# Adaptively normalised trunk: state-space layer, GLU, squared-ReLU MLPs and attention

A Trainium2 kernel in Tile, and a series of changes to it. Each change is traced through the code, then its result is given.

`ssm` handles the state-space layer in four units `ft` of eight groups for each half `s`; for each unit it builds `pp`, `q` and `bz` from powers of the state matrix, a block-local kernel `mt` by `ssm_k` and `ssm_k_copy`, and the carried state by `ssm_d` and `ssm_scan`. TensorE does transposes and products into the four-slot PSUM tags `mm` and `aux`, ScalarE evacuates and applies the table functions, VectorE and GpSimd do the elementwise work, and the Sync queue loads. SBUF tiles share tagged slots (`W`, `hid`, `sg`, `rstd`, `sqs`, `uz0` to `uz3`, `h0` to `h7`), and a slot passes to the next tile of its tag once every access to the old one has ended. Semaphores come from tracked reads and writes in code order; `after` adds manual edges. The GLU, MLPs and attention then stream weights split into a rounded part and a remainder, `wh` and `wl`.

## The inputs

The reference program's inputs, by name, type and shape:

~~~text
x: float32 [1, 512, 1024]
c: float32 [1, 1024]
ln_g: float32 [2, 2, 1024]
ada_w: float32 [2, 2, 1024, 3072]
ada_b: float32 [2, 2, 3072]
ssm_lam_re: float32 [1, 64, 64]
ssm_lam_im: float32 [1, 64, 64]
ssm_log_dt: float32 [1, 64]
ssm_b_re: float32 [1, 64, 64, 16]
ssm_b_im: float32 [1, 64, 64, 16]
ssm_c_re: float32 [1, 64, 16, 64]
ssm_c_im: float32 [1, 64, 16, 64]
ssm_d: float32 [1, 1024]
ssm_w_glu: float32 [1, 1024, 2048]
kv_g: float32 [1024]
kv_ada_w: float32 [1024, 2048]
kv_ada_b: float32 [2048]
w_kv: float32 [1024, 6144]
attn_w_q: float32 [1, 1024, 3072]
attn_w_o: float32 [1, 1024, 1024]
mlp_w1: float32 [2, 1024, 4096]
mlp_w2: float32 [2, 4096, 1024]
final_g: float32 [1024]
~~~

## The kernel

This version passes the check below. Parts that the changes do not touch are left out, as marked.

~~~python
import math
from contextlib import ExitStack, contextmanager
import concourse.bass as bass
import concourse.tile as tile
from concourse import mybir
from concourse._compat import with_exitstack
F32 = mybir.dt.float32
F32R = mybir.dt.float32r
AF = mybir.ActivationFunctionType
ALU = mybir.AluOpType
P = 128
D = 1024
KT = D // P
T = 512
FF = 4 * D
L = 8
NC = T // L
GI = 32
EPS = 1e-6
MAGIC = 1.5 * 2.0 ** 23
TWO_PI_1 = 6.28125
TWO_PI_2 = 0.0019350051879882812
# ... lines 23 to 25 left out
TWO_PI = 6.283185
NEG = -1e30
C_ID = 0
C_ONE = 128
C_SWAP = 256
C_DK = 384
C_SG = 416
C_REP = 418
C_MSK = 546
C_BLK = 562
C_MOD = 566
C_IOTA = 598
C_N = 662
HALF = [slice(0, T // 2), slice(T // 2, T)]
M_W = [64 * (qb + 1) + (256 if qb else 128) for qb in range(4)]
# ... lines 41 to 74 left out
class Trunk:
    def __init__(self, ctx, tc, a, out):
        self.tc, self.nc, self.a, self.out = tc, tc.nc, a, out
        self.dbg = {}
        self.sb = ctx.enter_context(tc.tile_pool(name="sb", bufs=1))
        self.ps = ctx.enter_context(tc.tile_pool(name="ps", bufs=1, space=bass.MemoryType.PSUM))
        self.dram = ctx.enter_context(tc.tile_pool(name="dr", bufs=1, space=bass.MemoryType.DRAM))
        self.n = 0
    def t(self, shape, tag, bufs=1, dt=F32):
        self.n += 1
        return self.sb.tile(shape, dt, name=f"{tag}_{self.n}", tag=tag, bufs=bufs)
    def w(self, shape, dt=F32):
        return self.t(shape, "W", 13, dt)
    def hid(self, shape, dt=F32):
        return self.t(shape, "hid", 4, dt)
    def mm_ps(self):
        self.n += 1
        return self.ps.tile([P, 512], F32, name=f"mm{self.n}", tag="mm", bufs=4)
    def aux_ps(self):
        self.n += 1
        return self.ps.tile([P, 512], F32, name=f"aux{self.n}", tag="aux", bufs=4)
    def setup(self):
# ... lines 97 to 115 left out
        nc.vector.tensor_tensor(self.cs, pt[:, 0:KT], ex, ALU.mult)
        self.cb = self.t([P, KT, 32], "aacc")
        nc.gpsimd.tensor_copy(self.cb, self.cs.unsqueeze(2).broadcast_to([P, KT, 32]))
    def vectors_load(self):
        nc, a = self.nc, self.a
        rows = [("ln_g", a["ln_g"].rearrange("l n (k p) -> (l n k) p", p=P), 32),
                ("kv_g", a["kv_g"].rearrange("(k p) -> k p", p=P), 8),
                ("final_g", a["final_g"].rearrange("(k p) -> k p", p=P), 8),
                ("kv_b", a["kv_ada_b"].rearrange("(k p) -> k p", p=P), 16),
                ("ada_b", a["ada_b"].rearrange("l n (k p) -> (l n k) p", p=P), 96)]
        self.vec_rows = []
        for gi, grp in enumerate((rows[:4], rows[4:])):
            n = sum(r[2] for r in grp)
            nat = self.t([n, P], f"vnat{gi}")
            o = 0
            for _, ap, m in grp:
                nc.sync.dma_start(nat[o:o + m], ap)
                o += m
            self.vec_rows.append((grp, n, nat))
    def vectors(self):
        nc = self.nc
        self.vec = {}
        for gi, (grp, n, nat) in enumerate(self.vec_rows):
            pt = self.aux_ps()
            nc.tensor.transpose(pt[:, 0:n], nat, self.ident[0:n, 0:n])
            col = self.t([P, n], f"vcol{gi}")
            nc.scalar.copy(col, pt[:, 0:n])
            o = 0
            for name, _, m in grp:
                self.vec[name] = col[:, o:o + m]
                o += m
    def load_x(self):
        nc, a = self.nc, self.a
        xn = [self.hid([P, 4, 512]) for _ in range(2)]
        xv = a["x"][0].rearrange("(c i l) (s f) -> i s c l f", i=2, l=4, s=2)
        for i in range(2):
            for s in range(2):
                nc.sync.dma_start(xn[i][s * 64:(s + 1) * 64], xv[i, s])
        self.x_nat = xn
        self.h = [self.t([P, T], f"h{k}") for k in range(KT)]
    def norm_x(self):
        nc = self.nc
        xn = self.x_nat
        ss = self.t([P, L], "ss")
        junk = self.t([P, 512], "sqs")
        for l in range(L):
            nc.scalar.activation(junk, xn[l // 4][:, l % 4], AF.Square, accum_out=ss[:, l:l + 1])
        pt = self.aux_ps()
        nc.tensor.matmul(pt[:, 0:L], self.swap, ss, start=True, stop=True)
        self.rs = self.t([P, L], "rs")
        nc.scalar.activation(self.rs, pt[:, 0:L], AF.Sqrt, bias=self.eps, scale=1.0 / D)
        self.xg = [None] * 2
    def scale_x(self, hf):
        self.xg[hf] = self.w([P, 16, L, 16])
        for l in range(L):
            self.nc.scalar.activation(self.xg[hf][:, :, l], self.x_nat[l // 4][:, l % 4, hf * 256:(hf + 1) * 256]
                                      .rearrange("p (g c) -> p g c", c=16), AF.Identity, scale=self.rs[:, l:l + 1])
    def transpose_x(self, fts):
        nc = self.nc
        for ft in fts:
            for hb in range(2):
                pt = self.mm_ps().rearrange("p (r s c) -> p r s c", r=4, s=2)
                for r in range(4):
                    nc.tensor.transpose(pt[:, r], self.x_nat[hb][:, r, ft * P:(ft + 1) * P], self.ident)
                for s in range(2):
                    hv = self.h[ft + 4 * s].rearrange("p (c l) -> p l c", l=L)
                    nc.scalar.copy(hv[:, hb * 4:hb * 4 + 4], pt[:, :, s, :])
    def skip(self):
        nc = self.nc
        pt = self.aux_ps()
        nc.tensor.transpose(pt[0:32, 0:64], self.dn.rearrange("g e c -> g (e c)"), self.ident[0:64, 0:64])
        self.dT = self.t([32, 64], "dT")
        nc.scalar.copy(self.dT, pt[0:32, 0:64])
    def spread_vectors(self):
        nc = self.nc
        m = self.t([P, 3, KT], "ada0")
        nc.scalar.copy(m[:, 0:2].rearrange("p i k -> p (i k)"), self.vec["ada_b"][:, 0:16])
        nc.scalar.copy(m[:, 2], self.vec["ln_g"][:, 0:8])
        po = self.aux_ps()
        for j in range(8):
            nc.tensor.matmul(po[0:32, j * 24:(j + 1) * 24], self.cst[:, C_ID + j * 16:C_ID + (j + 2) * 16],
                             m.rearrange("p i k -> p (i k)"), start=True, stop=True)
        self.spread = self.t([32, 3, 4, 2, 8], "lam")
        for i in range(3):
            nc.scalar.copy(self.spread[:, i].rearrange("p f s j -> p j s f"),
                                  po[0:32, 0:192].rearrange("p (j i s f) -> p i j s f", i=3, j=8, s=2)[:, i])
    def ada_load(self, fts, tags):
        nc = self.nc
        w = self.a["ada_w"][0, 0].rearrange("(k p) (i s n) -> p k i s n", p=P, i=3, s=2)[:, :, 0:2, :,
                                                                                    fts[0] * P:(fts[-1] + 1) * P]
        n = len(fts) * P
        kk = 4 if n == P else 1
        tiles = []
        for j in range(KT // kk):
            if tags[j] is None:
                t = self.w([P, kk, 2, 2, n])
            else:
                t = self.t([P, kk, 2, 2, n], f"uz{tags[j]}")
            for k in range(kk):
                nc.sync.dma_start(t[:, k], w[:, j * kk + k])
                tiles.append(t[:, k])
        return tiles
    def ada_dot(self, pa, tiles, ks):
        nc = self.nc
        n = tiles[0].shape[-1]
        for k in ks:
            for j in range(4):
                nc.tensor.matmul(pa[j * 32:(j + 1) * 32, 0:n], self.cb[:, k], tiles[k][:, j // 2, j % 2],
                                 start=(k == 0), stop=(k == KT - 1), tile_position=(0, j * 32))
    def ada_first(self, fts, pa):
        nc = self.nc
        nf = len(fts)
        ng = nf * 8
        msk = self.cst[:, C_MSK:C_MSK + 16].unsqueeze(1).broadcast_to([P, ng, 16])
        sel = self.t([P, ng, 16], "vnat1" if nf == 1 else "sqs")
        nc.vector.tensor_tensor(sel, pa[:, 0:ng * 16].rearrange("p (g c) -> p g c", c=16), msk, ALU.mult)
        red = self.t([P, ng], f"red{nf}")
        nc.vector.tensor_reduce(red, sel, mybir.AxisListType.X, ALU.add)
        rep = self.cst[:, C_REP:C_REP + P]
        pm = self.aux_ps()
        sp = self.spread[:, :, fts[0]:fts[-1] + 1].rearrange("p i f s j -> p i (f s j)")
        for i in range(3):
            nc.tensor.matmul(pm[:, i * ng * 2:(i + 1) * ng * 2], rep[0:32], sp[:, i], start=(i == 0), stop=False)
        blk = self.cst[:, C_BLK:C_BLK + 4].rearrange("p (i s) -> p i s", i=2)
        rb = self.t([P, 2, nf, 2, 8], f"redb{nf}")
        for i in range(2):
            nc.vector.tensor_tensor(rb[:, i], red.rearrange("p (f g) -> p f g", f=nf).unsqueeze(2)
                                    .broadcast_to([P, nf, 2, 8]),
                                    blk[:, i].unsqueeze(1).unsqueeze(3).broadcast_to([P, nf, 2, 8]), ALU.mult)
        nc.tensor.matmul(pm[:, 0:ng * 4], rep, rb.rearrange("p i f s g -> p (i f s g)"), start=False, stop=True)
        m = self.t([P, 3, nf, 2, 8], f"mod{nf}")
        for i, ft in enumerate(fts):
            self.mod[ft] = m[:, :, i]
        def finish():
            nc.vector.tensor_copy(m.rearrange("p i f s g -> p (i f s g)"), pm[:, 0:ng * 6])
            nc.vector.scalar_tensor_tensor(m[:, 1], m[:, 1], 1.0, m[:, 2], ALU.add, ALU.mult)
        return finish
    def ssm_in_tr(self, ft):
        nc = self.nc
        self.unit[ft] = self.unit[ft] or {}
        self.unit[ft]["ups"] = []
        xg = self.xg[ft // 2]
        for hb in range(2):
            pt = self.mm_ps().rearrange("p (g x) -> p g x", g=4)
            for j in range(4):
                g = ft % 2 * 8 + hb * 4 + j
                nc.tensor.transpose(pt[:, j], xg[:, g].rearrange("p l c -> p (l c)"), self.ident)
            self.unit[ft]["ups"].append(pt)
    def ssm_in(self, ft, hbs):
        nc = self.nc
        u = self.unit[ft]
        ut = u["uu"][:, 0]
        for hb in hbs:
            pt = u["ups"][hb]
            if hb and ft > 1:
                for j in range(4):
                    for s in range(2):
                        sh, g = [self.mod[ft][:, i, s, 4 + j:5 + j] for i in range(2)]
                        cs = slice(s * NC, (s + 1) * NC)
                        nc.scalar.activation(ut[:, 4 + j, cs], pt[:, j, cs], AF.Identity, scale=g, bias=sh)
                continue
            sh, g = [self.mod[ft][:, i, :, hb * 4:hb * 4 + 4].rearrange("p s g -> p g s")
                     .unsqueeze(3).broadcast_to([P, 4, 2, NC]) for i in range(2)]
            uv = ut[:, hb * 4:hb * 4 + 4].rearrange("p g (s c) -> p g s c", s=2)
            nc.vector.tensor_tensor(uv, pt.rearrange("p g (s c) -> p g s c", s=2), g, ALU.mult)
            nc.vector.tensor_tensor(uv, uv, sh, ALU.add)
    def cmul(self, eng, outr, outi, ar, ai, br, bi, t1, t2):
        eng.tensor_tensor(outr, ar, br, ALU.mult)
        eng.tensor_tensor(t1, ai, bi, ALU.mult)
        eng.tensor_tensor(outi, ar, bi, ALU.mult)
        eng.tensor_tensor(t2, ai, br, ALU.mult)
        eng.tensor_tensor(outr, outr, t1, ALU.subtract)
        eng.tensor_tensor(outi, outi, t2, ALU.add)
    def pinned(self, *only):
        @contextmanager
        def cm():
            start = self.here()
            yield
            self.pin(start, *only)
        return cm()
    def here(self):
        return len(self.nc.cur_bb.bb.instructions)
# ... lines 298 to 307 left out
    def ssm_params(self):
        nc, a = self.nc, self.a
        v = nc.vector
        G = 64
# ... lines 312 to 340 left out
        def two(y):
            return y.unsqueeze(1).broadcast_to([G, 2, G])
# ... lines 343 to 398 left out
    def ssm_powers(self):
        nc = self.nc
        v = nc.vector
        pool = nc.gpsimd
        G = 64
        q, qx = self.q, self.qx
        pt = self.aux_ps().rearrange("p (i g) -> p i g", g=G)
        for i in range(6):
            nc.tensor.transpose(pt[:, i], q[:, i].rearrange("g s n -> g (s n)"), self.ident[0:G, 0:G])
        pw = self.w([P, 4, 8, G])
        pwr, pwi, pcr, pci = [pw[:, i] for i in range(4)]
        t1, t2, t3, t4 = [qx[:, 16 + 4 * i:20 + 4 * i] for i in range(4)]
        v.tensor_copy(pwr[:, 0], pt[:, 0])
        v.tensor_copy(pwi[:, 0], pt[:, 1])
        pc0 = pw[:, 0:2, 7]
        v.tensor_copy(pc0, pt[:, 4:6])
        rq = self.t([P, 2, GI], "rq")
        for s in range(2):
            rows = slice(s * 64, s * 64 + 64)
            v.tensor_copy(rq[rows], pt[rows, 2:4, s * GI:(s + 1) * GI])
        self.y8, self.r8 = rq[:, 0], rq[:, 1]
        self.cmul(v, pcr[:, 7], pci[:, 7], pc0[:, 0], pc0[:, 1], pwr[:, 0], pwi[:, 0], t3[:, 0], t4[:, 0])
        n = 1
        while n < 8:
            br = pwr[:, n - 1:n].broadcast_to([P, n, G])
            bi = pwi[:, n - 1:n].broadcast_to([P, n, G])
            lo, hi = slice(8 - 2 * n, 8 - n), slice(8 - n, 8)
            self.cmul(v, pcr[:, lo], pci[:, lo], pcr[:, hi], pci[:, hi], br, bi, t3[:, 0:n], t4[:, 0:n])
            m = min(n, 7 - n)
            self.cmul(pool, pwr[:, n:n + m], pwi[:, n:n + m], pwr[:, 0:m], pwi[:, 0:m], br[:, 0:m], bi[:, 0:m],
                      t1[:, 0:m], t2[:, 0:m])
            n *= 2
        self.pw = (pwr, pwi, pcr, pci, pc0[:, 0], pc0[:, 1])
    def ssm_turns(self):
        v = self.nc.vector
        er = self.hid([P, GI, NC])
        ei = self.hid([P, GI, NC])
        self.rot = (er, ei)
        c = self.cst[:, C_IOTA:C_IOTA + NC].unsqueeze(1).broadcast_to([P, GI, NC])
        v.tensor_tensor(er, c, self.y8.unsqueeze(2).broadcast_to([P, GI, NC]), ALU.mult)
        v.tensor_scalar(ei, er, MAGIC, None, ALU.add)
        v.scalar_tensor_tensor(er, ei, MAGIC, er, ALU.subtract, ALU.subtract)
    def ssm_rotation(self):
        act = self.nc.scalar.activation
        er, ei = self.rot
        act(ei, er, AF.Sin, scale=-TWO_PI)
        act(er, er, AF.Abs)
        act(er, er, AF.Sin, scale=-TWO_PI, bias=self.half_pi)
    def pw4(self, i, ft, s, n):
        g = s * GI + ft * 8
        return self.pw[i][:, 0:n, g:g + 8].rearrange("p l g -> p g l").unsqueeze(3).broadcast_to([P, 8, n, 16])
    def ch4(self, x, i, ft, s, n):
        g = s * GI + ft * 8
        return x[:, i, g:g + 8].unsqueeze(2).broadcast_to([P, 8, n, 16])
    def ssm_p_tiles(self, ft):
        u = self.unit[ft] = self.unit[ft] or {}
        u["pp"] = self.w([P, 16, 8, 16])
        u["zs"] = self.w([P, 4, 8, NC])
    def ssm_p(self, ft, s, eng, eng2=None):
        u = self.unit[ft]
        tz = u["zs"][:, 2 * s:2 * s + 2].rearrange("p i g c -> p (i g c)").rearrange("p (g l c) -> p g l c", g=8, c=16)
        for eng, g in ((eng, slice(0, 5)), (eng2, slice(5, 8))) if eng2 else ((eng, slice(0, 8)),):
            pp, tp = u["pp"][:, s * 8 + g.start:s * 8 + g.stop], tz[:, g]
            pr, pi, b1, b2 = [x[:, g] for x in (self.pw4(2, ft, s, 8), self.pw4(3, ft, s, 8),
                                               self.ch4(self.bT, 0, ft, s, 8), self.ch4(self.bT, 1, ft, s, 8))]
            eng.tensor_tensor(pp, pr, b1, ALU.mult)
            eng.tensor_tensor(tp, pi, b2, ALU.mult)
            eng.tensor_tensor(pp, pp, tp, ALU.add)
    def ssm_p_tr(self, ft, s):
        nc = self.nc
        u = self.unit[ft]
        if s == 0:
            u["pT"] = self.w([P, 16, P])
        for hb in (2 * s, 2 * s + 1):
            pt = self.aux_ps().rearrange("p (g x) -> p g x", g=4)
            for j in range(4):
                nc.tensor.transpose(pt[:, j], u["pp"][:, hb * 4 + j].rearrange("p l c -> p (l c)"), self.ident)
            nc.scalar.copy(u["pT"][:, hb * 4:hb * 4 + 4], pt)
    def ssm_q(self, ft, eng):
        nc = self.nc
        u = self.unit[ft] = self.unit[ft] or {}
        u["uu"] = (self.w if ft < 2 else self.hid)([P, 2, 8, P])
        q = u["q"] = self.t([P, 16, 8, 16], f"uz{(ft + 1) % 4}")
        fl = u["uu"][:, 1].rearrange("p g x -> p (g x)")
        for s in range(2):
            g = s * GI + ft * 8
            g8 = slice(s * 8, s * 8 + 8)
            nc.scalar.copy(q[:, g8, 0], self.cT[:, 0, g:g + 8])
            qs = q[:, g8, 1:8]
            tq = fl[:, 0:896].rearrange("p (g l c) -> p g l c", g=8, c=16)
            eng.tensor_tensor(qs, self.pw4(0, ft, s, 7), self.ch4(self.cT, 0, ft, s, 7), ALU.mult)
            eng.tensor_tensor(tq, self.pw4(1, ft, s, 7), self.ch4(self.cT, 1, ft, s, 7), ALU.mult)
            eng.tensor_tensor(qs, qs, tq, ALU.subtract)
        bz = u["bz"] = self.bz[ft % 2]
        for s in range(2):
            g = s * GI + ft * 8
            g8 = slice(s * 8, s * 8 + 8)
            b8 = bz[:, 0:512].rearrange("p (g x) -> p g x", x=32)[:, g8, 16:32]
            tb = fl[:, 896:1024].rearrange("p (g c) -> p g c", c=16)
            c0 = [self.pw[4 + i][:, g:g + 8].unsqueeze(2).broadcast_to([P, 8, 16]) for i in range(2)]
            eng.tensor_tensor(b8, c0[0], self.bT[:, 0, g:g + 8], ALU.mult)
            eng.tensor_tensor(tb, c0[1], self.bT[:, 1, g:g + 8], ALU.mult)
            eng.tensor_tensor(b8, b8, tb, ALU.add)
        dk = u["dk"] = self.t([32, 16, 32], "rstd", 2)
        for s in range(2):
            g = s * GI + ft * 8
            eng.tensor_tensor(dk[:, s * 8:s * 8 + 8], self.dT[:, g:g + 8].unsqueeze(2).broadcast_to([32, 8, 32]),
                              self.cst[0:32, C_DK:C_DK + 32].unsqueeze(1).broadcast_to([32, 8, 32]), ALU.mult)
    def ssm_k(self, ft):
        nc = self.nc
        u = self.unit[ft]
        bz, q, dk = u["bz"], u["q"], u["dk"]
        pk = self.aux_ps().rearrange("p (j x) -> p j x", j=4)
        for j in range(4):
            for i in range(3):
                for q_ in range(4):
                    g = j * 4 + q_
                    o = pk[q_ * 32:(q_ + 1) * 32, j]
                    if i == 0:
                        nc.tensor.matmul(o, bz[:, 32 * g + 16:32 * g + 48], q[:, g, 0:8].rearrange("p l c -> p (l c)"),
                                         start=True, stop=False)
                    elif i == 1:
                        nc.tensor.matmul(o[:, 16:], bz[:, 32 * g:32 * g + 32], q[:, g, 0:7].rearrange("p l c -> p (l c)"),
                                         start=False, stop=False)
                    else:
                        nc.tensor.matmul(o[:, 0:32], self.ident[0:32, 0:32], dk[:, g],
                                         start=False, stop=True, tile_position=(0, q_ * 32))
        u["pk"] = pk
    def ssm_k_copy(self, ft, rows=range(4)):
        nc = self.nc
        u = self.unit[ft]
        pk = u["pk"]
        mt = u["mt"] = self.mt[ft % 2]
        for a_ in rows:
            z0 = 2 * a_ * 16
            ar = slice(a_ * 32, (a_ + 1) * 32)
            for q_ in range(4):
                i = nc.scalar.copy(mt[ar, q_, :, z0:], pk[q_ * 32:(q_ + 1) * 32, :, 0:P - z0])
        self.act_mark = i.ins
    def ssm_rt(self, ft):
        nc = self.nc
        rt = self.unit[ft]["rt"] = self.t([P, 8, NC], "sqs")
        nc.scalar.copy(rt[:, :, 1:], self.r8[:, ft * 8:ft * 8 + 8].unsqueeze(2).broadcast_to([P, 8, NC - 1]))
        nc.gpsimd.memset(rt[:, :, 0], 0.0)
    def ssm_d(self, ft):
        nc = self.nc
        u = self.unit[ft]
        ut, pT = u["uu"][:, 0], u["pT"]
        pd = u["d"] = []
        for i in range(2):
            d = self.mm_ps().rearrange("p (g c) -> p g c", g=8)
            for gi in range(8):
                for s in range(2):
                    nc.tensor.matmul(d[s * 64:(s + 1) * 64, gi], pT[:, s * 8 + gi, i * 64:(i + 1) * 64],
                                     ut[:, gi, s * 64:(s + 1) * 64], start=True, stop=True)
            pd.append(d)
    def ssm_scan(self, ft, eng):
        nc = self.nc
        v = nc.vector
        u = self.unit[ft]
        gs = slice(ft * 8, ft * 8 + 8)
        er, ei = [x[:, gs] for x in self.rot]
        rt = u["rt"]
        dr, di = u["d"]
        zr, zi, wr, wi = [u["zs"][:, i] for i in range(4)]
        tm = self.t([P, 8, NC], "sg", 2)
        v.tensor_tensor(zr, dr, er, ALU.mult)
        v.tensor_tensor(zi, dr, ei, ALU.mult)
        v.tensor_tensor(tm, di, ei, ALU.mult)
        tn = self.t([P, 8, NC], "sg", 2)
        v.tensor_tensor(tn, di, er, ALU.mult)
        v.tensor_tensor(zr, zr, tm, ALU.add)
        v.tensor_tensor(zi, tn, zi, ALU.subtract)
        fl = "p g c -> p (g c)"
        for z, w in ((zr, wr), (zi, wi)):
            v.tensor_tensor_scan(w.rearrange(fl), rt.rearrange(fl), z.rearrange(fl), 0.0, ALU.mult, ALU.add)
        S = u["S"] = u["zs"][:, 0:2].rearrange("p i g c -> p (i g c)").rearrange("p (g s c) -> p g s c", s=2, c=NC)
        v.memset(S[:, :, :, 0], 0.0)
        n = NC - 1
        wr, wi, er, ei = [x[:, :, 0:n] for x in (wr, wi, er, ei)]
        for i, (a1, b1, op) in enumerate(((er, ei, ALU.subtract), (ei, er, ALU.add))):
            e = eng[i]
            ta, tb = [self.t([P, 8, NC], "sg" if e is v else "rstd", 2)[:, :, 0:n] for _ in range(2)]
            e.tensor_tensor(ta, wr, a1, ALU.mult)
            e.tensor_tensor(tb, wi, b1, ALU.mult)
            for s in range(2):
                rows = slice(s * 64, s * 64 + 64)
                self.mark = v.tensor_tensor(S[i * 64:i * 64 + 64, :, s, 1:], ta[rows], tb[rows], op).ins
    def ssm_out(self, ft):
        nc = self.nc
        u = self.unit[ft]
        ut, S, q, mt = u["uu"][:, 0], u["S"], u["q"], u["mt"]
        y = u["zs"][:, 2:4].rearrange("p i g c -> p (i g c)").rearrange("p (l g c) -> p l g c", l=L, c=16)
        for hb in range(2):
            py = self.aux_ps().rearrange("p (g x) -> p g x", g=4)
            for jj in range(4):
                gi = hb * 4 + jj
                for s in range(2):
                    g = s * 8 + gi
                    nc.tensor.matmul(py[s * 64:(s + 1) * 64, jj], ut[:, gi, s * 64:(s + 1) * 64],
                                     mt[:, g % 4, g // 4], start=True, stop=False)
                for s in range(2):
                    g = s * 8 + gi
                    nc.tensor.matmul(py[s * 64:(s + 1) * 64, jj], S[:, gi, s],
                                     q[:, g].rearrange("p l c -> p (l c)"), start=False, stop=True)
            nc.scalar.copy(y[:, :, hb * 4:hb * 4 + 4], py.rearrange("p g (l c) -> p l g c", l=L))
        u["y"] = y
    def ssm_out_tr(self, ft):
        nc = self.nc
        y = self.unit[ft]["y"]
        eng = nc.gpsimd if ft in (1, 2) else nc.vector
        zz = self.unit[ft]["uu"][:, 1].rearrange("p g x -> p (g x)")
        z = [zz[:, s * T:(s + 1) * T] for s in range(2)]
        for hb in range(2):
            pt = self.aux_ps().rearrange("p (r s c) -> p r s c", r=4, s=2)
            for r in range(4):
                nc.tensor.transpose(pt[:, r], y[:, hb * 4 + r].rearrange("p g c -> p (g c)"), self.ident)
            for s in range(2):
                zv = z[s].rearrange("p (c l) -> p l c", l=L)
                nc.scalar.activation(zv[:, hb * 4:hb * 4 + 4], pt[:, :, s, :], AF.Gelu_apprx_tanh)
        uz = self.t([P, 4, T], f"uz{(ft + 1) % 4}", dt=F32R)
        for s in range(2):
            nc.scalar.copy(uz[:, 2 * s], z[s])
            self.z[ft + 4 * s] = (uz[:, 2 * s], uz[:, 2 * s + 1])
        def finish():
            for s in range(2):
                eng.tensor_tensor(uz[:, 2 * s + 1], z[s], uz[:, 2 * s].bitcast(F32), ALU.subtract)
        return finish
    def next_weights(self, depth=2):
        self.prefetch(depth + 1)
        return self.ready.pop(0)
    def prefetch(self, n, pool=()):
        while self.stream and len(self.ready) < n:
            p = pool[len(self.ready)] if pool else None
            self.ready.append(self.weights(self.stream.pop(0), p))
    def weight_stream(self):
        a = self.a
        w = a["ssm_w_glu"][0]
        s = [[w[:, ob * P:(ob + 1) * P], w[:, D + ob * P:D + (ob + 1) * P]] for ob in range(KT)]
        for layer in range(2):
            w1, w2 = a["mlp_w1"][layer], a["mlp_w2"][layer]
            for q in range(4):
                s += [[w1[:, q * D + c * 256:q * D + c * 256 + 256]] for c in range(4)]
                s += [[w2[q * D:(q + 1) * D, c * 256:c * 256 + 256]] for c in range(4)]
            if layer == 0:
                wk, wq, wo = a["w_kv"], a["attn_w_q"][0], a["attn_w_o"][0]
                for pair in range(KT):
                    if pair % 2 == 0:
                        s += [[wk[:, 3 * D + b * D + pair * P:3 * D + b * D + pair * P + 256]] for b in range(3)]
                    s += [[w_[:, b * D + pair * P:b * D + pair * P + P] for w_ in (wk, wq)] for b in range(3)]
                s += [[wo[:, c * 256:c * 256 + 256]] for c in range(4)]
        return s
    def weights(self, aps, pool=None):
        nc = self.nc
        raw = self.w([P, KT, 256])
        o = 0
        for ap in aps:
            n = ap.shape[1]
            nc.sync.dma_start(raw[:, :, o:o + n], ap.rearrange("(k p) n -> p k n", p=P))
            o += n
        wh = self.w([P, KT, 256], F32R)
        wl = self.w([P, KT, 256], F32R)
        for i in range(4 if pool is not None else 2):
            ks = slice(i, KT, 4) if pool is not None else slice(i * 4, i * 4 + 4)
            first = pool and i < pool
            h = (nc.gpsimd.tensor_copy if first else nc.scalar.copy)(wh[:, ks], raw[:, ks])
            eng = nc.gpsimd if first else nc.vector
            j = eng.tensor_tensor(wl[:, ks], raw[:, ks], wh[:, ks].bitcast(F32), ALU.subtract)
            if pool is not None and not first:
                self.after(h.ins, self.act_mark)
                self.after(j.ins, self.mark)
        return wh, wl
    def linear(self, w, u, outs, order=range(KT)):
        for i, o in enumerate(outs):
            for _ in self.linear_steps([x[:, :, i * P:(i + 1) * P] for x in w], u, o, order):
                pass
    def linear_steps(self, w, u, o, order=range(KT), stop=True, start=True):
        nc = self.nc
        wh, wl = w
        for k in order:
            uh, ul = u[k]
            nc.tensor.matmul(o, wh[:, k], uh, start=(start and k == order[0]), stop=False)
            nc.tensor.matmul(o, wh[:, k], ul, start=False, stop=False)
            self.pe_mark = nc.tensor.matmul(o, wl[:, k], uh, start=False, stop=(stop and k == order[-1])).ins
            yield
    def side(self, n):
        ends, self.ends = self.ends, []
        for end in ends:
            end()
        for _ in range(min(n, len(self.jobs))):
            self.ends.append(self.jobs.pop(0)())
    def side_rest(self):
        while self.jobs or self.ends:
            self.side(1)
    def after(self, i, j):
        self.tc.add_manual_dep(
            i, j.name, mybir.DependencyInfo(mybir.DependencyClass.NoSync, mybir.DependencyReason.DATA), reason="order")
    def h_add(self, k, src, gate, stats, cs=slice(0, T)):
        nc = self.nc
        self.mark = nc.vector.scalar_tensor_tensor(self.h[k][:, cs], src[:, cs], gate[:, k:k + 1], self.h[k][:, cs],
                                                   ALU.mult, ALU.add).ins
        if stats:
            self.square(k, cs)
    def square(self, k, cs):
        nc = self.nc
        if k == KT - 1:
            self.sq_last = self.t([P, T // 2], "aacc")
            nc.scalar.activation(self.sq_last, self.h[k][:, cs], AF.Square)
            return
        if k == 0:
            self.sq = self.t([P, T], "sqs")
        t = self.t([P, T], "sg", 2) if k else self.sq
        nc.scalar.activation(t[:, cs], self.h[k][:, cs], AF.Square)
        if k:
# ... lines 713 to 725 left out
    def pair(self, wt):
        return [[x[:, :, j * P:(j + 1) * P] for x in wt] for j in range(2)]
    def pump(self):
        if self.pending:
            self.pending.pop(0)()
    def pumped(self):
        while self.pending:
            self.pump()
        self.pin(self.pin_start, self.nc.tensor)
    def glu(self, gate):
        nc = self.nc
        u = [self.z[k] for k in range(KT)]
        def post(ob, ps, sg, cs=slice(0, T)):
            nc.vector.tensor_tensor(sg[:, cs], ps[:, cs], sg[:, cs], ALU.mult)
            self.h_add(ob, sg, gate, True, cs)
        def sigmoid(pg, tag="sg"):
            sg = self.t([P, T], tag, 2)
            nc.scalar.activation(sg, pg, AF.Sigmoid)
            return sg
# ... lines 745 to 779 left out
        def spread():
            for tb in range(2):
                nc.tensor.matmul(pa[:, tb * P:(tb + 1) * P], r[:, tb:tb + 1].broadcast_to([P, P]), self.ident,
                                 start=True, stop=True)
        return [columns] if self.columns_only else [columns, spread]
    def gain(self, g, scale, tag):
        o = self.t([P, KT], tag)
        self.nc.vector.scalar_tensor_tensor(o, scale, 1.0, g, ALU.add, ALU.mult)
        return o
    def u_parts(self, tiles):
        return [(tiles[k % 4][:, k // 4 * 2], tiles[k % 4][:, k // 4 * 2 + 1]) for k in range(KT)]
    def modulate(self, g, shift, u, half, share=False):
# ... lines 792 to 810 left out
    def some(self, steps, n=99):
        for _ in range(n):
            next(steps, None)
    def uz_tiles(self):
        return [self.t([P, 4, T], f"uz{k}", dt=F32R) for k in range(4)]
    def hid_tiles(self):
        return [self.hid([P, 4, T], F32R) for _ in range(4)]
# ... lines 818 to 824 left out
            def act(f, ps):
                rl = self.t([P, T], "sg", 2)
                nc.scalar.activation(rl, ps, AF.Relu)
                nc.scalar.activation(hu[f][0], rl, AF.Square)
                nc.vector.tensor_tensor(rl, rl, rl, ALU.mult)
                nc.vector.tensor_tensor(hu[f][1], rl, hu[f][0].bitcast(F32), ALU.subtract)
# ... lines 831 to 870 left out
    def masks(self):
        nc = self.nc
        self.msk = self.t([P, sum(M_W)], "bz", dt=mybir.dt.bfloat16)
        m = self.w([P, sum(M_W)])
        nc.sync.dma_start(m, self.a["msk"])
        nc.gpsimd.tensor_copy(self.msk, m)
    def attn_scores(self, pair, u, kq):
# ... lines 878 to 880 left out
        W = M_W[qb]
# ... lines 882 to 938 left out
    def attention(self, adaq, adakv, gate):
# ... lines 940 to 945 left out
        hs = self.dram.tile([KT, P, T], F32, name="h_spill")
# ... lines 947 to 1029 left out
        def feed():
            for pair in range(KT):
                if pair % 2 == 0:
                    yield from proj_v(pair // 2)
                yield from proj_kq(pair)
            yield from out_part()
# ... lines 1036 to 1045 left out
        KQ, V = 6 * 8 * 0.64, 12 * 8 * 0.327
# ... lines 1047 to 1072 left out
                        def turn_back(qb=u // 2, on=on, po=po, pair=pair):
                            nc.tensor.transpose(po[:, qb * P:(qb + 1) * P], on, self.ident)
                            if qb == 3:
                                o = ow[pair] = self.t([P, T], f"h{pair}")
                                nc.vector.tensor_copy(o.rearrange("p (b i r) -> p b r i", b=4, r=4),
                                                      po.rearrange("p (b r i) -> p b r i", b=4, r=4))
# ... lines 1079 to 1128 left out
    def ada_jobs(self, w, ncols, b, tag, shared=(1, 3)):
# ... lines 1130 to 1133 left out
        def job(c0):
            raw = self.w([P, KT, 256])
            nc.sync.dma_start(raw, w[:, c0:c0 + 256].rearrange("(k p) n -> p k n", p=P))
            if c0 // 256 % 4 in shared:
                nc.gpsimd.tensor_tensor(raw, raw, self.cs.unsqueeze(2).broadcast_to([P, KT, 256]), ALU.mult)
                for n in (4, 2, 1):
                    nc.gpsimd.tensor_tensor(raw[:, 0:n], raw[:, 0:n], raw[:, n:2 * n], ALU.add)
                acc, tr = raw[:, 0], raw[:, 1]
            else:
                acc, tr = self.t([P, 256], "aacc"), raw[:, 0]
                i = nc.vector.tensor_scalar(acc, raw[:, 0], self.cs[:, 0:1], None, ALU.mult)
                if not self.jobs_started:
                    self.jobs_started = True
                    self.after(i.ins, self.mark)
                for k in range(1, KT):
                    nc.vector.scalar_tensor_tensor(acc, raw[:, k], self.cs[:, k:k + 1], acc, ALU.mult, ALU.add)
            def tail():
                i = nc.vector.transpose(tr, acc)
                if tr is not raw[:, 0] and self.mark is not None:
                    self.after(i.ins, self.mark)
                nc.vector.tensor_reduce(part[:, c0 // 32:c0 // 32 + 8], tr.rearrange("p (n i) -> p n i", i=32),
                                        mybir.AxisListType.X, ALU.add)
                if c0 + 256 == ncols:
                    self.ends.append(finish)
            return tail
        def finish():
            pa = self.aux_ps()
            pv = part.rearrange("p (k c) -> p c k", c=4)
            for c in range(4):
                i = nc.tensor.matmul(pa[c * 32:(c + 1) * 32, 0:nk], self.cst[:, C_MOD:C_MOD + 32], pv[:, c],
                                     start=True, stop=True, tile_position=(0, c * 32))
                if c == 0 and self.pe_mark is not None:
                    self.after(i.ins, self.pe_mark)
            nc.vector.tensor_tensor(o, pa[:, 0:nk], b, ALU.add)
        for c0 in range(0, ncols, 256):
            self.jobs.append(lambda c0=c0: job(c0))
        return o
    def ssm(self, pool, dve):
        self.mod = [None] * 4
        self.vectors_load()
        w0 = self.ada_load([0], (0, 3))
        w1 = self.ada_load([1, 2, 3], (2, 0, 3, 0, 3, 0, 3, 0))
        d0, d1 = self.aux_ps(), self.aux_ps()
        self.ssm_powers()
        self.ada_dot(d0, w0, range(KT))
        self.ssm_p_tiles(0)
        self.norm_x()
        self.vectors()
        self.skip()
        self.ssm_q(0, pool)
        self.spread_vectors()
        self.ssm_p(0, 0, dve)
        self.ssm_p_tr(0, 0)
        self.nc.vector.reciprocal(self.rs, self.rs)
        mod_end = self.ada_first([0], d0)
        self.ssm_p(0, 1, dve)
        self.scale_x(0)
        self.ssm_p_tr(0, 1)
        self.ada_dot(d1, w1, range(0, 2))
        self.ssm_in_tr(0)
        self.ada_dot(d1, w1, range(2, 4))
        self.ssm_turns()
        mod_end()
        self.ssm_rt(0)
        self.ssm_rotation()
        self.ssm_q(1, pool)
        pe = ((pool,), (pool,), (pool,))
        for n in range(4):
            self.ssm_in(n, (0,) if n > 1 else (0, 1))
            self.ssm_d(n)
            if n == 0:
                self.scale_x(1)
                self.ada_dot(d1, w1, range(4, 8))
                self.transpose_x(range(4))
            if n == 3:
                self.ssm_k_copy(2)
                self.ssm_k_copy(3, (0, 1))
            if n:
                self.ssm_out(n - 1)
            if n == 3:
                self.ssm_k_copy(3, (2, 3))
            if n < 3:
                self.ssm_p_tiles(n + 1)
                self.ssm_p(n + 1, 0, dve)
                self.ssm_p_tr(n + 1, 0)
            self.ssm_scan(n, (dve, dve if n < 3 else pool))
            if n:
                end = self.ssm_out_tr(n - 1)
            if n < 3:
                self.ssm_k(n)
                if n == 0:
                    mod_end = self.ada_first([1, 2, 3], d1)
                self.ssm_in_tr(n + 1)
                self.ssm_p(n + 1, 1, *pe[n])
                if n < 2:
                    self.ssm_q(n + 2, pool)
                if n:
                    self.ssm_in(n + 1, (1,))
                if n == 2:
                    self.ssm_k(3)
            if n == 0:
                mod_end()
            else:
                end()
            if n < 3:
                self.ssm_p_tr(n + 1, 1)
                self.ssm_rt(n + 1)
            if n < 2:
                self.ssm_k_copy(n)
        self.ssm_out(3)
        self.ssm_out_tr(3)()
    def run(self):
        nc, a = self.nc, self.a
        stop = getattr(self, "stop", None)
        self.jobs_started = False
        self.jobs, self.ends, self.mark, self.pe_mark, self.pending = [], [], None, None, []
        self.r, self.rcol, self.columns_only = [None] * 2, [None] * 2, False
        self.stream, self.ready = self.weight_stream(), []
        self.setup()
        self.z = [None] * KT
        self.unit = [None] * 4
        pool, dve = nc.gpsimd, nc.vector
        self.ssm_params()
        with self.pinned():
            self.ssm(pool, dve)
        ab = self.vec["ada_b"]
        def ada(n, gate):
            c0, c1 = (2, 3) if gate else (0, 2)
            return self.ada_jobs(a["ada_w"][n // 2, n % 2][:, c0 * D:c1 * D], (c1 - c0) * D,
                                 ab[:, n * 24 + c0 * 8:n * 24 + c1 * 8], f"ada{n}{c0}")
        self.prefetch(3, (2, 0, 0))
        gates = [ada(0, True)]
        self.side(4)
        ada1 = ada(1, False)
        self.glu(gates[0])
        if stop == "h1":
            return
        self.side_rest()
        gates.append(ada(1, True))
        adakv = self.ada_jobs(a["kv_ada_w"], 2 * D, self.vec["kv_b"], "adakv")
        ada2 = ada(2, False)
        gates.append(ada(2, True))
        ada3 = ada(3, False)
        gates.append(ada(3, True))
        self.mlp(0, ada1, gates[1])
        if stop == "h2":
            return
        self.side_rest()
        self.masks()
        self.attention(ada2, adakv, gates[2])
        if stop == "h3":
            return
        self.columns_only = True
        self.mlp(1, ada3, gates[3])
        if stop == "h4":
            return
        self.final()
@with_exitstack
def trunk_kernel(ctx, tc, a, out):
    Trunk(ctx, tc, a, out).run()
_INS = ["x", "c", "ln_g", "ada_w", "ada_b", "ssm_lam_re", "ssm_lam_im", "ssm_log_dt", "ssm_b_re", "ssm_b_im",
        "ssm_c_re", "ssm_c_im", "ssm_d", "ssm_w_glu", "kv_g", "kv_ada_w", "kv_ada_b", "w_kv",
        "attn_w_q", "attn_w_o", "mlp_w1", "mlp_w2", "final_g"]
def kernel(**inputs):
# ... lines 1298 to 1306 left out
    for name, value in given.items():
        v = _np.ascontiguousarray(value)
        arrays[f"in_{name}_dram"] = v
        args[name] = nc.dram_tensor(f"in_{name}_dram", v.shape, _mybir.dt.from_np(v.dtype),
                                    kind="ExternalInput").ap()
    out = nc.dram_tensor("out_0_dram", (1, T, D), F32, kind="ExternalOutput").ap()
# ... lines 1313 to 1317 left out
~~~

## The check

Each version is built for the chip and then run in the instruction-level simulator with its race detector on. The run must end, and the outputs must be finite and agree with the reference within bounds. A version can fail by a data race (a PSUM bank conflict among them), a semaphore race, a deadlock, NaN or inf, wrong values, a read of memory that it has not written, or a refusal by the build. The simulator fills memory that was never written with NaN and refuses most reads of bytes that still belong to an earlier tile. Tile gives a tile its slot at its first write; tiles of one tag take their slots in the order in which the code first writes them, while other ready work may be reordered; a deadlock over slots is found when the kernel is built.

## Change 1, to the kernel above

~~~diff
--- before.py
+++ after.py
@@ -152,7 +152,6 @@
             for s in range(2):
                 nc.sync.dma_start(xn[i][s * 64:(s + 1) * 64], xv[i, s])
         self.x_nat = xn
-        self.h = [self.t([P, T], f"h{k}") for k in range(KT)]
     def norm_x(self):
         nc = self.nc
         xn = self.x_nat
@@ -170,9 +169,10 @@
         for l in range(L):
             self.nc.scalar.activation(self.xg[hf][:, :, l], self.x_nat[l // 4][:, l % 4, hf * 256:(hf + 1) * 256]
                                       .rearrange("p (g c) -> p g c", c=16), AF.Identity, scale=self.rs[:, l:l + 1])
-    def transpose_x(self, fts):
-        nc = self.nc
-        for ft in fts:
+    def transpose_x(self):
+        nc = self.nc
+        self.h = [self.t([P, T], f"h{k}") for k in range(KT)]
+        for ft in range(4):
             for hb in range(2):
                 pt = self.mm_ps().rearrange("p (r s c) -> p r s c", r=4, s=2)
                 for r in range(4):
@@ -207,27 +207,30 @@
         kk = 4 if n == P else 1
         tiles = []
         for j in range(KT // kk):
-            if tags[j] is None:
-                t = self.w([P, kk, 2, 2, n])
-            else:
-                t = self.t([P, kk, 2, 2, n], f"uz{tags[j]}")
+            if tags[j] == "h":
+                t = [self.t([P, T], f"h{j % 2 * 4 + i}")[:, 0:n] for i in range(4)]
+                tiles.append(t)
+                for i in range(4):
+                    nc.sync.dma_start(t[i], w[:, j, i // 2, i % 2])
+                continue
+            t = self.t([P, kk, 2, 2, n], tags[j])
             for k in range(kk):
                 nc.sync.dma_start(t[:, k], w[:, j * kk + k])
-                tiles.append(t[:, k])
+                tiles.append([t[:, k, i // 2, i % 2] for i in range(4)])
         return tiles
     def ada_dot(self, pa, tiles, ks):
         nc = self.nc
-        n = tiles[0].shape[-1]
+        n = tiles[0][0].shape[-1]
         for k in ks:
             for j in range(4):
-                nc.tensor.matmul(pa[j * 32:(j + 1) * 32, 0:n], self.cb[:, k], tiles[k][:, j // 2, j % 2],
+                nc.tensor.matmul(pa[j * 32:(j + 1) * 32, 0:n], self.cb[:, k], tiles[k][j],
                                  start=(k == 0), stop=(k == KT - 1), tile_position=(0, j * 32))
     def ada_first(self, fts, pa):
         nc = self.nc
         nf = len(fts)
         ng = nf * 8
         msk = self.cst[:, C_MSK:C_MSK + 16].unsqueeze(1).broadcast_to([P, ng, 16])
-        sel = self.t([P, ng, 16], "vnat1" if nf == 1 else "sqs")
+        sel = self.t([P, ng, 16], "sg", 2)
         nc.vector.tensor_tensor(sel, pa[:, 0:ng * 16].rearrange("p (g c) -> p g c", c=16), msk, ALU.mult)
         red = self.t([P, ng], f"red{nf}")
         nc.vector.tensor_reduce(red, sel, mybir.AxisListType.X, ALU.add)
@@ -1171,8 +1174,8 @@
     def ssm(self, pool, dve):
         self.mod = [None] * 4
         self.vectors_load()
-        w0 = self.ada_load([0], (0, 3))
-        w1 = self.ada_load([1, 2, 3], (2, 0, 3, 0, 3, 0, 3, 0))
+        w0 = self.ada_load([0], ("uz0", "uz3"))
+        w1 = self.ada_load([1, 2, 3], ("uz2", "h", "h", "uz0", "uz3", "h", "h", "uz0"))
         d0, d1 = self.aux_ps(), self.aux_ps()
         self.ssm_powers()
         self.ada_dot(d0, w0, range(KT))
@@ -1191,20 +1194,17 @@
         self.ssm_p_tr(0, 1)
         self.ada_dot(d1, w1, range(0, 2))
         self.ssm_in_tr(0)
-        self.ada_dot(d1, w1, range(2, 4))
+        self.ada_dot(d1, w1, range(2, 5))
         self.ssm_turns()
         mod_end()
+        self.scale_x(1)
         self.ssm_rt(0)
         self.ssm_rotation()
         self.ssm_q(1, pool)
-        pe = ((pool,), (pool,), (pool,))
+        split = ((dve,), (pool,), (dve, pool))
         for n in range(4):
             self.ssm_in(n, (0,) if n > 1 else (0, 1))
             self.ssm_d(n)
-            if n == 0:
-                self.scale_x(1)
-                self.ada_dot(d1, w1, range(4, 8))
-                self.transpose_x(range(4))
             if n == 3:
                 self.ssm_k_copy(2)
                 self.ssm_k_copy(3, (0, 1))
@@ -1215,16 +1215,22 @@
             if n < 3:
                 self.ssm_p_tiles(n + 1)
                 self.ssm_p(n + 1, 0, dve)
+                if n == 0:
+                    self.ada_dot(d1, w1, range(5, 8))
+                    mod_end = self.ada_first([1, 2, 3], d1)
                 self.ssm_p_tr(n + 1, 0)
             self.ssm_scan(n, (dve, dve if n < 3 else pool))
             if n:
                 end = self.ssm_out_tr(n - 1)
             if n < 3:
+                if n == 0:
+                    self.ssm_in_tr(1)
                 self.ssm_k(n)
+                if n:
+                    self.ssm_in_tr(n + 1)
                 if n == 0:
-                    mod_end = self.ada_first([1, 2, 3], d1)
-                self.ssm_in_tr(n + 1)
-                self.ssm_p(n + 1, 1, *pe[n])
+                    self.transpose_x()
+                self.ssm_p(n + 1, 1, *split[n])
                 if n < 2:
                     self.ssm_q(n + 2, pool)
                 if n:
~~~

The change loads four of the `ada_w` row blocks into the `h` tags, moves `scale_x(1)` ahead of the unit loop, moves `ada_first([1, 2, 3], d1)` before `ssm_scan(0)` and runs `transpose_x` after it. Two things are to be checked: whether `ada_dot` has read every `h` slot before `transpose_x` first writes it, and whether `transpose_x` can get `mm` slots while `ssm_in_tr(1)` holds its two.

`f"h{j % 2 * 4 + i}"` sends `w1[1]` and `w1[5]` to `h4` to `h7`, and `w1[2]` and `w1[6]` to `h0` to `h3`, with one slot per tag. `ada_dot` over `range(0, 2)` and `range(2, 5)` reads the first pair before the loop, which frees the slots for the second pair's DMAs. `self.ada_dot(d1, w1, range(5, 8))` reads the second pair in pass 0, ahead of `self.transpose_x()`. The Scalar copies into `hv` that first write the new `h` tiles therefore wait only on matmuls written earlier.

The `mm` tag has four slots. In code order `ssm_in_tr(0)` takes two, `ssm_d(0)` two, `ssm_in_tr(1)` two and `transpose_x` eight. `ssm_in(0, (0, 1))` frees the first two for `ssm_in_tr(1)`. The first four Vector multiplies of `ssm_scan(0)` are the readers of `dr` and `di`, and they free the other two.

The eight tiles rotate through that pair, each emptied by two Scalar copies that need nothing from `ssm_in(1)`. The slot waits of `ssm_in_tr(1)` and `transpose_x` all point back in the code. The second pair's DMAs wait for matmuls written later, but those matmuls read only loads written ahead of these DMAs. `sel` moves to `sg`, so it does not wait for the `sqs` slot that unit 0's `rt` holds until `ssm_scan(0)`. No circle forms.

Verdict: it passes the check.

Result: the version passed the check.

## Change 2, on top of change 1

~~~diff
--- before.py
+++ after.py
@@ -542,7 +542,7 @@
         nc = self.nc
         rt = self.unit[ft]["rt"] = self.t([P, 8, NC], "sqs")
         nc.scalar.copy(rt[:, :, 1:], self.r8[:, ft * 8:ft * 8 + 8].unsqueeze(2).broadcast_to([P, 8, NC - 1]))
-        nc.gpsimd.memset(rt[:, :, 0], 0.0)
+        nc.vector.memset(rt[:, :, 0], 0.0)
     def ssm_d(self, ft):
         nc = self.nc
         u = self.unit[ft]
@@ -552,8 +552,8 @@
             d = self.mm_ps().rearrange("p (g c) -> p g c", g=8)
             for gi in range(8):
                 for s in range(2):
-                    nc.tensor.matmul(d[s * 64:(s + 1) * 64, gi], pT[:, s * 8 + gi, i * 64:(i + 1) * 64],
-                                     ut[:, gi, s * 64:(s + 1) * 64], start=True, stop=True)
+                    self.pe_mark = nc.tensor.matmul(d[s * 64:(s + 1) * 64, gi], pT[:, s * 8 + gi, i * 64:(i + 1) * 64],
+                                     ut[:, gi, s * 64:(s + 1) * 64], start=True, stop=True).ins
             pd.append(d)
     def ssm_scan(self, ft, eng):
         nc = self.nc
@@ -657,7 +657,9 @@
         o = 0
         for ap in aps:
             n = ap.shape[1]
-            nc.sync.dma_start(raw[:, :, o:o + n], ap.rearrange("(k p) n -> p k n", p=P))
+            i = nc.sync.dma_start(raw[:, :, o:o + n], ap.rearrange("(k p) n -> p k n", p=P))
+            if pool is not None:
+                self.after(i.ins, self.unit_mark, mybir.DependencyClass.Sync)
             o += n
         wh = self.w([P, KT, 256], F32R)
         wl = self.w([P, KT, 256], F32R)
@@ -693,9 +695,9 @@
     def side_rest(self):
         while self.jobs or self.ends:
             self.side(1)
-    def after(self, i, j):
+    def after(self, i, j, kind=mybir.DependencyClass.NoSync):
         self.tc.add_manual_dep(
-            i, j.name, mybir.DependencyInfo(mybir.DependencyClass.NoSync, mybir.DependencyReason.DATA), reason="order")
+            i, j.name, mybir.DependencyInfo(kind, mybir.DependencyReason.DATA), reason="order")
     def h_add(self, k, src, gate, stats, cs=slice(0, T)):
         nc = self.nc
         self.mark = nc.vector.scalar_tensor_tensor(self.h[k][:, cs], src[:, cs], gate[:, k:k + 1], self.h[k][:, cs],
@@ -1201,33 +1203,29 @@
         self.ssm_rt(0)
         self.ssm_rotation()
         self.ssm_q(1, pool)
-        split = ((dve,), (pool,), (dve, pool))
+        split = ((pool,), (dve, pool), (dve, pool))
         for n in range(4):
             self.ssm_in(n, (0,) if n > 1 else (0, 1))
             self.ssm_d(n)
-            if n == 3:
-                self.ssm_k_copy(2)
-                self.ssm_k_copy(3, (0, 1))
             if n:
                 self.ssm_out(n - 1)
-            if n == 3:
-                self.ssm_k_copy(3, (2, 3))
             if n < 3:
                 self.ssm_p_tiles(n + 1)
                 self.ssm_p(n + 1, 0, dve)
                 if n == 0:
                     self.ada_dot(d1, w1, range(5, 8))
                     mod_end = self.ada_first([1, 2, 3], d1)
+                if n > 1:
+                    end()
                 self.ssm_p_tr(n + 1, 0)
             self.ssm_scan(n, (dve, dve if n < 3 else pool))
+            if n == 3:
+                end()
             if n:
                 end = self.ssm_out_tr(n - 1)
             if n < 3:
-                if n == 0:
-                    self.ssm_in_tr(1)
+                self.ssm_in_tr(n + 1)
                 self.ssm_k(n)
-                if n:
-                    self.ssm_in_tr(n + 1)
                 if n == 0:
                     self.transpose_x()
                 self.ssm_p(n + 1, 1, *split[n])
@@ -1235,17 +1233,17 @@
                     self.ssm_q(n + 2, pool)
                 if n:
                     self.ssm_in(n + 1, (1,))
-                if n == 2:
-                    self.ssm_k(3)
             if n == 0:
                 mod_end()
-            else:
-                end()
             if n < 3:
                 self.ssm_p_tr(n + 1, 1)
                 self.ssm_rt(n + 1)
-            if n < 2:
                 self.ssm_k_copy(n)
+            if n == 2:
+                self.unit_mark = self.pe_mark
+                self.ssm_k(3)
+                self.ssm_k_copy(3)
+        end()
         self.ssm_out(3)
         self.ssm_out_tr(3)()
     def run(self):
~~~

The change reorders the `ssm_k`, `ssm_k_copy` and `end()` calls in the unit loop, moves a `memset` to the Vector engine and ties the first weight loads to `unit_mark`. Two things are to be checked: whether each `mt[ft % 2]` and `bz[ft % 2]` is rewritten only after its last reader, and whether the `Sync` dependency on `unit_mark` names a matmul that completes without those loads.

`ssm_out(0)` reads `mt[0]` in pass 1, and `ssm_k_copy(2)` rewrites it at the end of pass 2. `ssm_out(1)` reads `mt[1]` early in pass 2, and `ssm_k_copy(3)` rewrites it in that pass's last lines. For `bz`, `ssm_k(0)` stands before `ssm_q(2, pool)` in pass 0 and `ssm_k(1)` before `ssm_q(3, pool)` in pass 1; units 2 and 3 have no later writer in `ssm`. Each rewrite is tracked against reads written above it, so each reader gets its own unit's data.

`ssm_d` sets `self.pe_mark` at every matmul, so `self.unit_mark = self.pe_mark` in pass 2 names the last matmul of `ssm_d(2)`. Its inputs are unit 2's `pT` and `ut`. The tied loads are the six DMAs of `self.prefetch(3, (2, 0, 0))`, written after `self.ssm` returns.

Their `raw` tiles come later in tag `W` than every tile of `ssm`, so unit 2 never queues behind them. The Trainium skill's DMA page puts the semaphore wait on the issuing sequencer; `ssm`'s own Sync loads are all written earlier. The matmul completes without the tied loads.

Verdict: it passes the check.

Result: the version passed the check.

## Change 3, on top of change 2

~~~diff
--- before.py
+++ after.py
@@ -1207,6 +1207,8 @@
         for n in range(4):
             self.ssm_in(n, (0,) if n > 1 else (0, 1))
             self.ssm_d(n)
+            if n == 3:
+                end()
             if n:
                 self.ssm_out(n - 1)
             if n < 3:
@@ -1215,29 +1217,28 @@
                 if n == 0:
                     self.ada_dot(d1, w1, range(5, 8))
                     mod_end = self.ada_first([1, 2, 3], d1)
-                if n > 1:
+                if n == 2:
                     end()
                 self.ssm_p_tr(n + 1, 0)
             self.ssm_scan(n, (dve, dve if n < 3 else pool))
-            if n == 3:
-                end()
-            if n:
-                end = self.ssm_out_tr(n - 1)
             if n < 3:
                 self.ssm_in_tr(n + 1)
-                self.ssm_k(n)
                 if n == 0:
+                    self.ssm_k(0)
                     self.transpose_x()
+                    mod_end()
                 self.ssm_p(n + 1, 1, *split[n])
                 if n < 2:
                     self.ssm_q(n + 2, pool)
                 if n:
                     self.ssm_in(n + 1, (1,))
-            if n == 0:
-                mod_end()
-            if n < 3:
                 self.ssm_p_tr(n + 1, 1)
                 self.ssm_rt(n + 1)
+            if n:
+                end = self.ssm_out_tr(n - 1)
+            if 0 < n < 3:
+                self.ssm_k(n)
+            if n < 3:
                 self.ssm_k_copy(n)
             if n == 2:
                 self.unit_mark = self.pe_mark
~~~

The change moves `ssm_out_tr(n - 1)` and, for units one and two, `ssm_k(n)` to the end of the loop body, and shifts the `end()` and `mod_end()` calls. Two things are to be checked: whether the `rstd` slots of the `dk` tiles are released in an order that lets `ssm_q` proceed, and whether `bz[ft % 2]` holds unit `ft`'s own values when `ssm_k(ft)` reads it.

Tag `rstd` has two slots, which the `dk` tiles of units 0 and 1 take before the loop. `ssm_k(0)` reads unit 0's tile before `ssm_q(2, pool)`, so unit 2's `dk` gets that slot. In pass 1 `ssm_q(3, pool)` now precedes `ssm_k(1)`, and its `dk` waits for `ssm_k(1)` to read unit 1's. Within `ssm_q` the `bz` writes stand above the `dk` writes, and `ssm_k(1)` needs only the former from that call, so the slot is released and `ssm_q(3)` ends.

`u["bz"] = self.bz[ft % 2]` is a reference to one of two buffers. `ssm_q(1, pool)` fills `bz[1]` before the loop. `ssm_q(3, pool)` in pass 1 rewrites `b8` for all 16 groups of that same buffer, with `g = s * GI + 24`. `ssm_k(1)` comes after it in the code, so tracking orders its read behind the rewrite.

The 32 matmuls of `i == 0` and `i == 1` thus pair unit 3's `bz` with unit 1's `q`. `ssm_k_copy(1)` stores the product in `mt[1]`, and `ssm_out(1)` applies it to unit 1, so `z[1]` and `z[5]` are wrong.

Verdict: it gives wrong values.

Result: the version gave wrong values.

~~~text
output 0 (1, 512, 1024): relative error 1.180e-01 (under 2e-2 is asked for); farthest at (0, 223, 388): -5.0421142578125 for -1.5413650274276733
~~~

## Change 4, on top of change 2

~~~diff
--- before.py
+++ after.py
@@ -486,7 +486,6 @@
         for s in range(2):
             g = s * GI + ft * 8
             g8 = slice(s * 8, s * 8 + 8)
-            nc.scalar.copy(q[:, g8, 0], self.cT[:, 0, g:g + 8])
             qs = q[:, g8, 1:8]
             tq = fl[:, 0:896].rearrange("p (g l c) -> p g l c", g=8, c=16)
             eng.tensor_tensor(qs, self.pw4(0, ft, s, 7), self.ch4(self.cT, 0, ft, s, 7), ALU.mult)
@@ -527,7 +526,7 @@
                         nc.tensor.matmul(o[:, 0:32], self.ident[0:32, 0:32], dk[:, g],
                                          start=False, stop=True, tile_position=(0, q_ * 32))
         u["pk"] = pk
-    def ssm_k_copy(self, ft, rows=range(4)):
+    def ssm_k_copy(self, ft, copy, rows=range(4)):
         nc = self.nc
         u = self.unit[ft]
         pk = u["pk"]
@@ -542,7 +541,7 @@
         nc = self.nc
         rt = self.unit[ft]["rt"] = self.t([P, 8, NC], "sqs")
         nc.scalar.copy(rt[:, :, 1:], self.r8[:, ft * 8:ft * 8 + 8].unsqueeze(2).broadcast_to([P, 8, NC - 1]))
-        nc.vector.memset(rt[:, :, 0], 0.0)
+        nc.gpsimd.memset(rt[:, :, 0], 0.0)
     def ssm_d(self, ft):
         nc = self.nc
         u = self.unit[ft]
@@ -1205,8 +1204,13 @@
         self.ssm_q(1, pool)
         split = ((pool,), (dve, pool), (dve, pool))
         for n in range(4):
-            self.ssm_in(n, (0,) if n > 1 else (0, 1))
+            if n < 3:
+                self.ssm_in(n, (0,) if n > 1 else (0, 1))
             self.ssm_d(n)
+            if n == 3:
+                end()
+                self.ssm_k(3)
+                self.ssm_k_copy(3, self.nc.scalar.copy)
             if n:
                 self.ssm_out(n - 1)
             if n < 3:
@@ -1215,34 +1219,33 @@
                 if n == 0:
                     self.ada_dot(d1, w1, range(5, 8))
                     mod_end = self.ada_first([1, 2, 3], d1)
-                if n > 1:
+                if n == 2:
                     end()
                 self.ssm_p_tr(n + 1, 0)
             self.ssm_scan(n, (dve, dve if n < 3 else pool))
-            if n == 3:
-                end()
-            if n:
-                end = self.ssm_out_tr(n - 1)
             if n < 3:
                 self.ssm_in_tr(n + 1)
                 self.ssm_k(n)
                 if n == 0:
                     self.transpose_x()
+                    mod_end()
                 self.ssm_p(n + 1, 1, *split[n])
                 if n < 2:
                     self.ssm_q(n + 2, pool)
                 if n:
                     self.ssm_in(n + 1, (1,))
-            if n == 0:
-                mod_end()
-            if n < 3:
                 self.ssm_p_tr(n + 1, 1)
                 self.ssm_rt(n + 1)
-                self.ssm_k_copy(n)
+            if n == 2:
+                self.ssm_in(3, (0,))
+                self.ssm_k_copy(2, dve.tensor_copy, range(2))
+                self.ssm_k_copy(2, self.nc.scalar.copy, range(2, 4))
+            if n:
+                end = self.ssm_out_tr(n - 1)
+            if n < 2:
+                self.ssm_k_copy(n, self.nc.scalar.copy)
             if n == 2:
                 self.unit_mark = self.pe_mark
-                self.ssm_k(3)
-                self.ssm_k_copy(3)
         end()
         self.ssm_out(3)
         self.ssm_out_tr(3)()
~~~

The change drops a scalar copy from `ssm_q`, adds a `copy` parameter to `ssm_k_copy`, returns a `memset` to GpSimd and reorders the unit loop, with `ssm_k(3)` in the last pass. Two things are to be checked: whether `mt[1]` is rewritten by `ssm_k_copy(3)` only after `ssm_out(1)` has read it, and whether every element of `q` that `ssm_k` and `ssm_out` read has been written.

`ssm_out(1)` is the `ssm_out(n - 1)` of pass 2 and reads `mt[1]` there. `self.ssm_k_copy(3, self.nc.scalar.copy)` stands in pass 3, so its rewrite is tracked behind that read. The new `copy` argument is never used: the body still calls `nc.scalar.copy`, and both calls for unit 2 write `mt[0]`, last read by `ssm_out(0)` in pass 1. That place holds.

`q` is `[P, 16, 8, 16]` under tag `f"uz{(ft + 1) % 4}"`, which is `uz1` for unit 0. The remaining writes go to `qs = q[:, g8, 1:8]`. The deleted line was the one that wrote index 0 of the third axis, 16 x 16 = 256 of 2048 words in each partition. Nothing that `ssm` calls between `ssm_q(0, pool)` and `ssm_k(0)` writes them.

The `i == 0` matmul of `ssm_k(0)` in pass 0 reads `q[:, g, 0:8]`, index 0 included, ahead of `ssm_out(0)` in pass 1. Those words hold whatever the `uz1` slot held before: bytes of an earlier tile, whose read the simulator refuses, or the NaN fill. A chip would multiply stale numbers into the kernel.

Verdict: it reads memory that it has not written, or goes out of bounds.

Result: the version read memory that it had not written, or went out of bounds.

~~~text
RuntimeError: Attempt to read data for sbuf tensor uz1_68_376 (id: 61) accessed memory that's potentially conflicting with
  - uz1_11_86 (line 85, id: 15)
~~~
